# A change to a kernel

A Trainium2 kernel in raw Bass. Each change is traced through the code before it is run; then its result is given, and at the end why.

## The inputs

From the reference program:

~~~python
D_MODEL = 2048
BATCH = 1
SEQ = 256
DEPTH = 1
HEAD_DIM = 128
GRID_W = 64
Q_BLOCK = 128
A_Q_HEADS = 8
A_KV_HEADS = 2
A_GROUP = A_Q_HEADS // A_KV_HEADS
B_HEADS = 8
WIN_ROWS_MAX = 8
WIN_COLS = 16
A_WIDTH = A_Q_HEADS * HEAD_DIM
B_WIDTH = B_HEADS * HEAD_DIM
MIX_WIDTH = A_WIDTH + B_WIDTH
A_KV_WIDTH = A_KV_HEADS * HEAD_DIM
IN_WIDTH = A_WIDTH + 2 * A_KV_WIDTH + 3 * B_WIDTH
D_FF = 4 * D_MODEL
PLE_DIM = 256
ROPE_THETA = 10000.0
ROPE_AXIS_DIM = HEAD_DIM // 2
NORM_EPS = 1e-6
CTX_LEN = 256
D_CONV = D_MODEL // 2
CONV_WIDTH = 31
CONV_PAD = (CONV_WIDTH - 1) // 2
D_HGRN = D_MODEL // 2
HGRN_HEAD_DIM = 128
HGRN_HEADS = D_HGRN // HGRN_HEAD_DIM
HGRN_CHUNK = 64
D_FF_2 = 4 * D_MODEL
N_MOD = 6
EPS = 1e-6
D_IN = 5 * D_HGRN + 2 * D_CONV + 2 * D_MODEL
_drawn_inputs = setup_inputs
def setup_inputs(seed=0):
    out = dict(first_inputs(seed))
    for name, value in second_inputs(seed + 1).items():
        if name != "x":
            out[name + "_2"] = value
    return out
def setup_inputs(seed=0):
    import zlib
    import numpy as np
    out = dict(_drawn_inputs(seed))
    spreads = {}
    factors = {'q_norm': 3.73,
     'k_norm': 3.203,
     'pre_ple_norm': 5.635,
     'ctx_2': 8.0,
     'c_ctx_2': 8.0,
     'b_mod_2': 3.637,
     'norm_pre_mix_2': 5.952,
     'norm_post_mix_2': 7.9,
     'norm_pre_mlp_2': 6.643,
     'norm_post_mlp_2': 7.849,
     'conv_dw_b_2': 64.0,
     'conv_ln_g_2': 64.0,
     'conv_ln_b_2': 200.0,
     'hgrn_lb_logits_2': 8.0,
     'hgrn_norm_g_2': 8.0}
    for name, (base, spread) in spreads.items():
        noise = np.random.default_rng([zlib.crc32(name.encode()), seed]).standard_normal(out[name].shape)
        drawn = base * np.exp(spread * noise) if base else spread * noise
        out[name] = __import__('jax').numpy.asarray(drawn.astype(out[name].dtype))
    for name, factor in factors.items():
        out[name] = (out[name] * factor).astype(out[name].dtype)
    return out
~~~

## The kernel

This version passes the check below. Parts that the changes do not touch are left out, as marked.

~~~python
from contextlib import ExitStack
import numpy as np
import concourse.bass as bass
from concourse import mybir
ALU = mybir.AluOpType
ACT = mybir.ActivationFunctionType
F32 = mybir.dt.float32
F32R = mybir.dt.float32r
I8 = mybir.dt.int8
AX_X = mybir.AxisListType.X
P = 128
T = 256
TH = T // P
D = 2048
KT = D // P
NCH = 512
HD = 128
# ... lines 18 to 25 left out
EPS = 1e-6
# ... lines 27 to 30 left out
NSLOT = 4
X_PARTS = [(0, 1), (1, 2), (2, 4), (4, 8)]
N_WARM = 11
NMOD = 6
# ... lines 35 to 38 left out
COL = {}
# ... lines 40 to 45 left out
STACK = 4
# ... lines 47 to 51 left out
MODS = ["normc", "norm3", "norm4"]
NORMS = ["norm0", "norm1", "norm2"] + MODS
POSTS = ["post0", "post1", "post2", "post3", "post4"]
def turned_inputs(a):
    def by_column(name):
        v = np.asarray(a[name], np.float32).reshape(-1)
        if name in ("c_2", "c_ctx_2"):
            return np.repeat(v.reshape(-1, ROWS_OF).T, STACK, axis=0)
        return v.reshape(-1, P).T
    columns = np.concatenate([by_column(name) for name, _ in VECS], 1)
    assert columns.shape == (P, NCOL)
    turned = {"x_turned": a["x"][0].reshape(T, KT, P).transpose(2, 1, 0),
# ... lines 64 to 70 stand in the diff
    t = np.arange(T)
    n = HD // 4
    freq = (np.float32(10000.0) ** (-np.arange(n, dtype=np.float32) / np.float32(n))).astype(np.float32)
# ... lines 74 to 88 left out
    split = []
# ... lines 90 to 102 left out
        for th in range(TH):
# ... lines 104 to 114 left out
def build(nc, I, out):
    ctx = ExitStack()
    with ctx:
# ... lines 118 to 120 left out
        def at(name, shape, dt, offset):
            size = int(np.prod(shape[1:])) * (1 if dt == I8 else 4)
            assert offset + size <= limit, (name, offset + size, limit)
            return nc.alloc_sbuf_tensor_at(name, shape, dt, offset=offset)
# ... lines 125 to 131 left out
        K = 1024
        raw = sb("raw", [P, NSLOT, 2, NCH], F32)
        whi_at = cursor[0]
        whi = sb("whi", [P, NSLOT, 2, NCH], F32R)
        wlo_at = cursor[0]
        wlo = sb("wlo", [P, NSLOT, 2, NCH], F32R)
        xhi_at = cursor[0]
        xhi = sb("xhi", [P, KT, T], F32R)
        xlo_at = cursor[0]
        xlo = sb("xlo", [P, KT, T], F32R)
        hhi_at = cursor[0]
        hhi = sb("hhi", [P, KT, T], F32R)
        hlo_at = cursor[0]
        hlo = sb("hlo", [P, KT, T], F32R)
        res_at = cursor[0]
        res = sb("res", [P, TH, D], F32)
# ... lines 148 to 151 left out
        mcol = sb("mcol", [P, 5, KT], F32)
        modT = sb("modT", [P, NMOD * KT], F32)
# ... lines 154 to 159 left out
        tcol = sb("tcol", [P, 2, 2, T], F32)
        stat = sb("stat", [P, 128], F32)
# ... lines 162 to 169 left out
        xs = at("xs", [P, TH, D], F32, work_at + 16 * K)
        yrow = at("yrow", [P, TH, D], F32, work_at)
        gbc = at("gbc", [P, D], F32, work_at + 32 * K)
        rrow = at("rrow", [P, TH, NCH], F32, work_at + 32 * K)
        sqrow = at("sqrow", [P, TH, NCH], F32, work_at + 36 * K)
        erow = at("erow", [P, TH, D], F32, work_at + 16 * K)
        trow = at("trow", [P, TH, D], F32, work_at + 16 * K)
        tjunk = at("tjunk", [P, D], F32, work_at + 32 * K)
        cjunk = at("cjunk", [P, D], F32, hhi_at)
        gbc1 = at("gbc1", [P, D], F32, hlo_at)
        gbc2 = at("gbc2", [P, D], F32, work_at)
        y3row = at("y3row", [P, TH, NCH], F32, xhi_at)
# ... lines 182 to 190 stand in the diff
        pturned = at("pturned", [P, PLE // P, T], F32, work_at + 56 * K)
        xturned = at("xturned", [P, KT, T], F32, hhi_at)
        xjunk = [at("xjunk0", [P, D], F32, work_at + 4 * K), at("xjunk1", [P, D], F32, work_at + 22 * K)]
        MSLOT = 4
# ... lines 195 to 250 left out
        hidden_blocks = nc.dram_tensor("hidden_blocks", (P, STACK, TH * STACK * BLK), F32, kind="Internal").ap()
# ... lines 252 to 265 left out
        ps = ctx.enter_context(nc.psum_tensor("ps", [P, 8, NCH], F32))
        TB = [4, 5]
        MB = 6
        landed = [sem(f"landed{i}") for i in range(NSLOT)]
        hi_done = sem("hi_done")
        lo_done = sem("lo_done")
        pe_done = sem("pe_done")
        acc_free = sem("acc_free")
        t_done = sem("t_done")
        t_free = sem("t_free")
        t_hi = sem("t_hi")
        x_lo = sem("x_lo")
# ... lines 278 to 314 left out
        ms_done = sem("ms_done")
        rstd_done = sem("rstd_done")
        mcol_done = sem("mcol_done")
        lb_diff = sem("lb_diff")
        lb_exp = sem("lb_exp")
        ht_done = sem("ht_done")
        ht_out = sem("ht_out")
        lb_out = sem("lb_out")
        ht_in = sem("ht_in")
# ... lines 324 to 384 left out
        S = {}
# ... lines 386 to 389 left out
            S["res", k] = sem(f"res_{k}")
# ... lines 391 to 394 left out
            S["sq", k] = sem(f"sq_{k}")
        S["y", "post2"] = sem("y_post2")
        y2_sum = sem("y2_sum")
        yx_sum = sem("yx_sum")
        half_done = sem("half_done")
# ... lines 400 to 408 left out
        SS, SQ = 52, 120
        Y2, YX, X2 = 96, 104, 112
# ... lines 411 to 414 left out
        PART_LOADS = D // (2 * ROWS_OF)
        NSB = DFF // D
        plan = {}
# ... lines 418 to 438 left out
        MODQ, MOD_AT, SUM_AT, RED_AT = [], {}, {}, {}
        UNITS, UNIT_END = [], []
        n_ops = 0
        for name, c0, per in MOD_PLAN:
# ... lines 443 to 465 left out
        def mix_slots(table, first, n, f):
            def run(qs):
                return lambda: [f(q) for q in (qs if isinstance(qs, list) else [qs])]
            at_slot = {8 * c + u: qs for (name, c), row in table.items() if name == "mix" for u, qs in row.items()}
            return {u: run(at_slot[first + u]) for u in range(n) if first + u in at_slot}
        def merge(*extras):
            out = {}
            for e in extras:
                for u, f in e.items():
                    out.setdefault(u, []).append(f)
# ... lines 476 to 481 stand in the diff
        def place(table):
            out = {}
            for a, f in table.items():
                out.setdefault(a // 8, {})[a % 8] = f
            return out
        def slots(table, first, n=8):
            return {s - first: f for s, f in table.items() if first <= s < first + n}
# ... lines 489 to 492 left out
        TG = {}
# ... lines 494 to 500 left out
        def by_blocks(k, i, c):
            return c < 3 and (k == "mlp2" and i != 1)
# ... lines 503 to 529 left out
            def chunk(w, p, col, n=8, s=0, extra=()):
                for u in range(n):
                    load(w[:, u, :, bass.ds(col, NCH)], p + u, s + u)
                    if u in extra:
                        extra[u]()
# ... lines 535 to 610 left out
        def _(act):
            def split(p, s):
                if isinstance(p, int) and p >= n_pieces:
                    return
                act.wait_ge(landed[s % NSLOT], (p - s % NSLOT) * 4 + 16)
                if not (isinstance(p, int) and p < NSLOT):
                    act.wait_ge(pe_done, p - (NSLOT - 1))
                nc.scalar.activation(whi[:, s % NSLOT], raw[:, s % NSLOT], ACT.Copy).then_inc(hi_done, 1)
            def chunk(p, evac=None, n=8, s=0, extra=(), held=0):
                for u in range(n):
                    if u in extra:
                        extra[u]()
                    if u < n - held:
                        split(p + (3 + u), s + 3 + u)
                if evac:
                    act.wait_ge(pe_done, p + n)
                    evac()
# ... lines 628 to 737 left out
            def psum_squares(k, c, g):
                for th in range(TH):
                    ins = nc.scalar.activation(erow[:, th, c * NCH:(c + 1) * NCH], ps[:, bank(g) + th], ACT.Square,
                                               accum_out=stat[:, SS + 4 * th + c:SS + 4 * th + c + 1])
                ins.then_inc(S["sq", k], 1)
# ... lines 743 to 758 left out
            def norm1_square():
                act.wait_ge(S["res", "post0"], 4)
                nc.scalar.activation(yrow[:, 0], res[:, 0], ACT.Square, accum_out=stat[:, 0:1]).then_inc(ss_done, 1)
            def mlp(k, u0, scale, extras):
                p0, g0 = plan[k]
                t0 = TG[k][0]
                for i in range(NSB):
                    for j, (kind, c) in enumerate(SEQ):
                        g = g0 + len(SEQ) * i + j
                        def blocks_out(c=j - 1, i=i):
                            n = VIA.index((k, i, c))
                            act.wait_ge(ht_done, n + 1)
                            act.dma_start(hidden_blocks, hturned[:].rearrange("p g t k b -> p g (t k b)")).then_inc(ht_out, 16)
                        def blocks_in(c=j - 1, i=i):
                            n = VIA.index((k, i, c))
                            act.wait_ge(ht_out, 16 * (n + 1))
                            act.wait_ge(t_free, t0 + 8 * i + 2 * c)
                            for g in range(STACK):
                                src = bass.AP(hidden_blocks.tensor, g * TH * STACK * BLK,
                                              [[STACK * TH * STACK * BLK, BLK], [BLK * STACK * TH * STACK * BLK, STACK], [1, TH * STACK * BLK]])
                                act.dma_start(hgather[BLK * g:BLK * (g + 1)].rearrange("p i t k b -> p i (t k b)"), src).then_inc(ht_in, 16)
                        def blocks_high(c, i):
                            n = VIA.index((k, i, c))
                            act.wait_ge(ht_in, 16 * STACK * (n + 1))
                            for th in range(TH):
                                nc.scalar.activation(hhi[:, 4 * c:4 * c + 4, th * P:(th + 1) * P].rearrange("p k (i b) -> p k i b", b=BLK),
                                                     hgather[:, :, th].rearrange("p i k b -> p k i b"), ACT.Copy).then_inc(t_hi, 1)
# ... lines 786 to 791 left out
                        def relu(c=c, i=i, g=g):
                            act.wait_ge(sq_done, i * 8 + (2 * (u0 + c) + 2))
                            if scale and i == 0 and c == 0:
                                act.wait_ge(rstd_done, RMS["norm1"] + 1)
                            for th in range(TH):
                                ins = nc.scalar.activation(rrow[:, th], ps[:, bank(g) + th], ACT.Relu,
                                                           scale=stat[:, 8 + th:9 + th] if scale else 1.0)
                            ins.then_inc(acc_free, 1)
                        evac = relu if kind == "U" else evac_to(yrow, c * NCH, g) if i == 0 else None
# ... lines 801 to 807 stand in the diff
            def context_in():
                act.wait_ge(spill, 16)
                act.dma_start(trow[:], rows_of(I["ctx_2"][0])).then_inc(ctx_in, 16)
            def context_square(th):
                act.wait_ge(ctx_in, 16)
                act.wait_ge(ss_done, 2 * WHOLE["normc"] + th)
                nc.scalar.activation(tjunk[:], trow[:, th], ACT.Square, accum_out=stat[:, th:th + 1]).then_inc(ss_done, 1)
# ... lines 815 to 817 left out
            def mod_high(k, g, dst, gain, shift):
                t0 = TG[k][0]
# ... lines 820 to 824 left out
                for j in range(2):
                    kt = 2 * g + j
                    ins = nc.scalar.activation(tcol[:, g % 2, j], ps[:, TB[(t0 + g) % 2], j * T:(j + 1) * T], ACT.Identity,
                                               scale=gain[:, kt:kt + 1], bias=shift[:, kt:kt + 1])
# ... lines 829 to 1149 left out
            def row_squares(th):
                act.wait_ge(reload, 32)
                act.wait_ge(merged, 4)
                if th:
                    act.wait_ge(S["sq", "norm4"], th)
                nc.scalar.activation(x2junk[:], res[:, th], ACT.Square, accum_out=stat[:, X2 + th:X2 + th + 1]).then_inc(S["sq", "norm4"], 1)
            def scaled_squares(c):
                act.wait_ge(acc_free, g0 + c + 3)
                if c:
                    act.wait_ge(y2_sum, c if c < 3 else 4)
                for th in range(TH):
# ... lines 1161 to 1186 stand in the diff
                    act.wait_ge(S["sq", "post4"], c)
                for th in range(TH):
                    ins = nc.scalar.activation(ojunk[:, th], yrow[:, th, c * NCH:(c + 1) * NCH], ACT.Square,
# ... lines 1190 to 1198 stand in the diff
                act.wait_ge(last_sum, th + 1)
                nc.scalar.activation(ojunk[:, th], yrow[:, th, 3 * NCH:], ACT.Square, accum_out=stat[:, SS + 4 * th + 3:SS + 4 * th + 4])\
                    .then_inc(last_sq, 1)
        @block.tensor
        def _(pe):
            def turn(t, parts):
                if t >= 2:
                    pe.wait_ge(t_free, t - 1)
                for c, src in parts:
                    ins = nc.tensor.transpose(ps[:, TB[t % 2], c:c + P], src, ident)
                ins.then_inc(t_done, 1)
            def norm_turn(k, g, xs=xs):
                turn(TG[k][0] + g, [(j * T + th * P, xs[:, th, (2 * g + j) * P:(2 * g + j + 1) * P])
                                    for j in range(2) for th in range(TH)])
            def chunk(p, g, hi, lo, n=8, s=0, par=None, inserts=None, tokens=None):
                par = g if par is None else par
                pe.wait_ge(acc_free, g + 1)
                for u in range(n):
# ... lines 1217 to 1219 left out
                    def products(m, a, b):
                        for th in range(TH):
                            for k in range(2):
                                kt = 2 * u + k
                                ins = nc.tensor.matmul(ps[:, bank(par) + th], a[:, kt, th * P:(th + 1) * P],
                                                       b[:, (s + u) % NSLOT, k], start=(kt == 0 and m == 0),
                                                       stop=(kt == 2 * n - 1 and m == 2))
                        return ins
                    if high_ready:
                        high_ready()
                    pe.wait_ge(hi_done, p + (u + 1))
                    products(0, hi, whi)
                    if low_ready:
                        low_ready()
# ... lines 1234 to 1240 stand in the diff
                        kt = 2 * u + k
                        ins = nc.tensor.matmul(ps[:, bank(g) + th], a[:, kt, th * P:(th + 1) * P], b[:, u % NSLOT, k],
                                               start=kt == 0 and m == 0, stop=kt == KT - 1 and m == 2)
                    return ins
                for u in range(8 - NSLOT):
                    pe.wait_ge(hi_done, p + u + 1)
                    for th in range(TH):
                        products(u, th, 0, hi, whi)
                    for th in range(TH):
                        products(u, th, 1, lo, whi)
                    pe.wait_ge(lo_done, p + u + 1)
# ... lines 1252 to 1257 stand in the diff
                    pe.wait_ge(lo_done, p + u + 1)
                    ins = products(u, 0, 2, hi, wlo)
                ins.then_inc(half_done, 1)
                for u in range(8 - NSLOT, 8):
                    products(u, 1, 0, hi, whi)
                    products(u, 1, 1, lo, whi)
                    products(u, 1, 2, hi, wlo).then_inc(pe_done, 1)
            def high_of(k, u):
                return lambda: pe.wait_ge(t_hi, TG[k][1] + u + 1)
# ... lines 1267 to 1356 left out
            for c in range(4):
                chunk(p0 + c, g0 + c, hhi, hlo, n=1, s=c,
                      inserts={2: {0: lambda: [turn1(0), turn1(1)]}, 3: {0: lambda: turn1(2)}}.get(c, {}))
# ... lines 1360 to 1363 left out
            def mlp(k, u0, extras, first):
                p0, g0 = plan[k]
                t0 = TG[k][0]
                for i in range(NSB):
                    for j, (kind, c) in enumerate(SEQ):
                        def turn_hidden(c=SEQ[j - 1][1], i=i):
                            pe.wait_ge(sq_done, i * 8 + (2 * (u0 + c) + 4))
                            for h in range(2):
# ... lines 1372 to 1377 left out
                                ins.then_inc(t_done, 1 + (skipped(k, i, c) if c == 3 and h == 0 else 0))
                        def hidden(u, i=i):
                            m = i * 8 + (u // 2 * 2 + 2 if by_blocks(k, i, u // 2) else u + 1)
# ... lines 1381 to 1386 stand in the diff
                        chunk(p0 + 8 * n, g0 + n, *st,
                              inserts=merge(extras.get(n, {}), {3: turn_hidden} if 1 <= j <= 4 and not by_blocks(k, i, j - 1) else {}, sum_inserts(k, n)),
                              tokens=first if n == 0 else {u: hidden(u) for u in range(8)} if kind == "D" and c == 0 else {})
                for f in sum_inserts(k, len(SEQ) * NSB).values():
                    f()
            def context_turn(g):
                pe.wait_ge(S["xn", "normc"], 1)
                pe.wait_ge(S["xm", "normc"], 1)
# ... lines 1395 to 1526 left out
                def parts(hh, d, th):
                    c, c2 = (2 * pair + hh) * HD, (pair % 2 * 2 + hh) * HD
                    return rows5r[:, RF + d, th, c:c + HD], LFR[pair // 2][:, d, th, c2:c2 + HD]
# ... lines 1530 to 1628 left out
            for c in range(4):
                chunk(p0 + 4 * c, g0 + c, hhi[:, HH:KT], hlo[:, HH:KT], n=4,
                      inserts=merge(slots(ho_slots, 4 * c, 4), mix_slots(SUM_AT, 16 + 4 * c, 4, mod_turn)),
                      tokens={} if c else {u: (high_of("o2", u), low_of("o2", u)) for u in range(4)})
            p0, g0 = plan["wo2"]
            def wo_rest(u):
                for g in {2: (6,), 3: (7,)}.get(u, ()):
                    y_turn(g)
# ... lines 1637 to 1656 stand in the diff
            def step(ins):
                steps[0] += 1
                ins.then_inc(dve_step, 1)
                dve.wait_ge(dve_step, steps[0])
            def split(p, s):
                if isinstance(p, int) and p >= n_pieces:
                    return
                dve.wait_ge(hi_done, p + 1)
                nc.vector.tensor_tensor(wlo[:, s % NSLOT], raw[:, s % NSLOT], whi[:, s % NSLOT].bitcast(F32), ALU.subtract)\
                    .then_inc(lo_done, 1)
# ... lines 1667 to 1675 left out
            def plain_low(k, g, gain, hi, lo):
                t0, h0 = TG[k]
                dve.wait_ge(t_hi, h0 + g + 1)
                for j in range(2):
                    kt = 2 * g + j
# ... lines 1681 to 1831 left out
            def chunk_mean_square(k, at):
                dve.wait_ge(S["sq", k], 4)
                step(nc.vector.tensor_reduce(stat[:, 0:2], stat[:, at:at + 8].rearrange("p (h c) -> p h c", c=4), AX_X, ALU.add))
                nc.vector.tensor_scalar(stat[:, 4:6], stat[:, 0:2], 1.0 / D, EPS, ALU.mult, ALU.add).then_inc(ms_done, 1)
# ... lines 1836 to 1846 left out
            def post_res(k, row, c):
                dve.wait_ge(rstd_done, RMS[k] + 1)
                cs = slice(c * NCH, (c + 1) * NCH)
                for th in range(TH):
                    ins = nc.vector.scalar_tensor_tensor(out=res[:, th, cs], in0=row[:, th, cs], scalar=stat[:, 8 + th:9 + th],
                                                         in1=res[:, th, cs], op0=ALU.mult, op1=ALU.add)
                ins.then_inc(S["res", k], 1)
# ... lines 1854 to 1874 left out
            def mlp(k, u0, extras):
                p0, g0 = plan[k]
                t0, h0 = TG[k]
                for i in range(NSB):
                    for j, (kind, c) in enumerate(SEQ):
# ... lines 1880 to 1885 left out
                        def blocks_low(c, i):
                            for th in range(TH):
                                dve.wait_ge(t_hi, i * 8 + (h0 + 2 * c + th + 1))
                                cs = slice(th * P, (th + 1) * P)
                                nc.vector.tensor_tensor(hlo[:, 4 * c:4 * c + 4, cs].rearrange("p k (i b) -> p k i b", b=BLK),
                                                        hgather[:, :, th].rearrange("p i k b -> p k i b"),
                                                        hhi[:, 4 * c:4 * c + 4, cs].rearrange("p k (i b) -> p k i b", b=BLK).bitcast(F32),
                                                        ALU.subtract).then_inc(t_free, 1)
                        def turned(c=SEQ[j - 1][1], i=i):
                            for h in range(2):
                                dve.wait_ge(t_hi, i * 8 + (h0 + 2 * c + h + 1))
                                kt = 4 * c + 2 * h
                                nc.vector.tensor_tensor(hlo[:, kt:kt + 2], ps[:, TB[(t0 + h) % 2]].rearrange("p (a b) -> p a b", a=2),
                                                        hhi[:, kt:kt + 2].bitcast(F32), ALU.subtract).then_inc(t_free, 1)
                        def down(c=c, g=g0 + n):
                            for th in range(TH):
                                y = yrow[:, th, c * NCH:(c + 1) * NCH]
                                ins = nc.vector.tensor_tensor(y, ps[:, bank(g) + th], y, ALU.add)
                            ins.then_inc(acc_free, 1)
# ... lines 1905 to 1911 stand in the diff
                dve.wait_ge(m_red, n_ctx_units)
                nc.vector.tensor_tensor(modT[:, 0:NX], mps[:, 0:NX, 0], bmod[:, 0:NX], ALU.add)
                nc.vector.tensor_tensor(modT1[:], mps[:, 0:NX, 1], bmod[:, 0:NX], ALU.add).then_inc(mod_out, 1)
            def mod_gain(n, part, c, gain):
                nc.vector.scalar_tensor_tensor(out=mcol[:, n], in0=(modT1 if c else modT)[:, part * KT:(part + 1) * KT], scalar=1.0, in1=col(gain),
                                               op0=ALU.add, op1=ALU.mult).then_inc(mcol_done, 1)
# ... lines 1918 to 1941 left out
                nc.vector.tensor_scalar(dst[:, 1], src[:, 1], stat[:, 9:10], None, ALU.mult).then_inc(S["xm", k], 1)
            def mod_low(k, g, hi, lo):
                dve.wait_ge(t_hi, TG[k][1] + g + 1)
                nc.vector.tensor_tensor(lo[:, 2 * g:2 * g + 2], tcol[:, g % 2], hi[:, 2 * g:2 * g + 2].bitcast(F32), ALU.subtract)\
                    .then_inc(x_lo, 1)
# ... lines 1947 to 1975 left out
                nc.vector.tensor_tensor(res[:, :, cs], res[:, :, cs], yrow[:, :, cs], ALU.add).then_inc(S["res", "post1"], 1)
# ... lines 1977 to 2167 left out
            def y_low(g):
                t0, h0 = TG["y"]
# ... lines 2170 to 2188 left out
            def row_mean_square():
                dve.wait_ge(S["sq", "norm4"], TH)
# ... lines 2191 to 2244 stand in the diff
                nc.vector.tensor_tensor(mcol[:, 4], modT[:, NM:], col("norm_post_mlp_2"), ALU.mult).then_inc(mcol_done, 1)
            def post4_gain(c):
                dve.wait_ge(S["sq", "post4"], c + 1)
                dve.wait_ge(gb_out, 32)
                cs = slice(c * NCH, (c + 1) * NCH)
# ... lines 2250 to 2262 stand in the diff
                dve.wait_ge(last_sum, th + 1)
                nc.vector.tensor_tensor(y3row[:, th], y, gbc4[:, cs], ALU.mult).then_inc(S["yg", "post4"], 1)
                dve.wait_ge(S["sq", "post4"], 3)
                dve.wait_ge(last_sq, th + 1)
                step(nc.vector.tensor_reduce(stat[:, th:th + 1], stat[:, SS + 4 * th:SS + 4 * th + 4], AX_X, ALU.add))
                nc.vector.tensor_scalar(stat[:, 4 + th:5 + th], stat[:, th:th + 1], 1.0 / D, EPS, ALU.mult, ALU.add).then_inc(ms_done, 1)
            def last_rows(th):
                dve.wait_ge(rstd_done, RMS["post4"] + 1 + th)
# ... lines 2271 to 2280 left out
        def _(pool):
            half = stat[:, 64:80]
# ... lines 2283 to 2287 left out
            def rstd(k):
                pool.wait_ge(ms_done, RMS[k] + 1)
                nc.gpsimd.tensor_tensor(stat[:, 8:10], stat[:, 4:6], stat[:, 64:66], ALU.pow).then_inc(rstd_done, 1)
# ... lines 2291 to 2349 left out
            nc.gpsimd.tensor_tensor(stat[:, 50:52], stat[:, 48:50], stat[:, 64:66], ALU.pow).then_inc(ln_pow, 1)
            keys(1)
# ... lines 2352 to 2363 stand in the diff
                nc.gpsimd.tensor_tensor(stat[:, 8 + th:9 + th], stat[:, 4 + th:5 + th], half[:, 0:1], ALU.pow).then_inc(rstd_done, 1)
INPUTS = ["x", "p", "pre_mix_norm", "w_in", "q_norm", "k_norm", "rel_pos_bias", "w_o", "post_mix_norm", "pre_mlp_norm",
# ... lines 2366 to 2376 left out
    I = {name: nc.dram_tensor(name, a.shape, mybir.dt.from_np(a.dtype), kind="ExternalInput").ap()
         for name, a in arrays.items()}
# ... lines 2379 to 2382 left out
~~~

## The check

Each version is built for the chip and then run in the instruction-level simulator with its race detector on. The run must end, and the outputs must be finite and agree with the reference within bounds. A version can fail by a data race, a semaphore race, a deadlock, NaN or inf, wrong values, a read of memory that it has not written, or a refusal by the build. The simulator fills memory that was never written with NaN and refuses most reads of bytes that still belong to an earlier tile.

## Change 1, to the kernel above

~~~diff
--- before.py
+++ after.py
@@ -64,7 +64,7 @@
               "p_turned": a["p"][0, 0].reshape(T, PLE // P, P).transpose(2, 1, 0),
               "gain_columns": columns[:, 0:KT], "vector_columns": columns[:, KT:]}
     return {k: np.ascontiguousarray(v) for k, v in turned.items()}
-ROOTS = ["norm0", "post0", "norm1", "normc", "post1", "norm2", "post2", "norm3", "post3", "norm4", "post4"]
+ROOTS = ["norm0", "post0", "norm1", "normc", "post1", "norm2", "post2", "norm3", "post3", "norm4", "post3b", "norm4b", "post4"]
 RMS = {k: n for n, k in enumerate(ROOTS)}
 WHOLE = {k: n for n, k in enumerate(("norm0", "norm1", "normc", "post1", "norm2"))}
 def shape_constants():
@@ -182,9 +182,9 @@
         gbc4 = at("gbc4", [P, D], F32, work_at + 16 * K)
         ojunk = at("ojunk", [P, TH, NCH], F32, work_at + 24 * K)
         sig = at("sig", [P, TH, NCH], F32, tcol_at)
-        yjunk = at("yjunk", [P, TH, NCH], F32, xlo_at)
-        djunk = at("djunk", [P, TH, NCH], F32, xlo_at + 4 * K)
-        x2junk = at("x2junk", [P, D], F32, xlo_at + 8 * K)
+        yjunk = at("yjunk", [P, TH, NCH], F32, xlo_at + 8 * K)
+        djunk = at("djunk", [P, TH, NCH], F32, xlo_at + 12 * K)
+        x2junk = at("x2junk", [P, D], F32, xlo_at)
         rjunk = at("rjunk", [P, TH, NCH], F32, work_at + 44 * K)
         crow = at("crow", [P, TH, D], F32, xhi_at)
         hrow = at("hrow", [P, TH, D], F32, xlo_at)
@@ -476,6 +476,8 @@
             return {u: (lambda fs=fs: [f() for f in fs]) for u, fs in out.items()}
         def bank(g):
             return 2 * (g % 2)
+        HALF_ROWS = [(0, 0), (0, 1), (1, 0), (1, 1), (0, 2), (1, 2), (0, 3), (1, 3)]
+        HALF_OF = {th_c: q for q, th_c in enumerate(HALF_ROWS)}
         EBANK = (4, 0)
         def ctx_group(c):
             return plan["ctx"][1] + c if c < 4 else plan["ctxb"][1] + c - 4
@@ -801,7 +803,7 @@
                         chunk(p0 + 8 * (len(SEQ) * i + j), evac,
                               extra=merge(extras.get(len(SEQ) * i + j, {}), {} if j < 1 or j > 4 else
                                           {3: blocks_out, 6: blocks_in} if by_blocks(k, i, j - 1) else {TURN_U: turned},
-                                          {1: lambda i=i, j=j: blocks_high(j - 2, i)} if 2 <= j <= 4 and by_blocks(k, i, j - 2) else {}))
+                                          {3: lambda i=i, j=j: blocks_high(j - 2, i)} if 2 <= j <= 4 and by_blocks(k, i, j - 2) else {}))
             def embedding_out():
                 act.wait_ge(acc_free, plan["mlp1"][1] + 2)
                 act.dma_start(e_scratch, erow[:]).then_inc(spill, 16)
@@ -1161,26 +1163,49 @@
                     ins = nc.scalar.activation(yjunk[:, th], yrow[:, th, c * NCH:(c + 1) * NCH], ACT.Square,
                                                accum_out=stat[:, Y2 + 4 * th + c:Y2 + 4 * th + c + 1])
                 ins.then_inc(y2_sum, 1)
-            def last_squares(g):
-                act.wait_ge(y2_sum, 3)
-                for th, (count, done) in enumerate(((0, y2_sum), (7, S["sq", "post3"]))):
-                    if count:
-                        act.wait_ge(yx_sum, count)
-                    nc.scalar.activation(erow[:, th, 3 * NCH:], ps[:, bank(g) + th], ACT.Square,
-                                         accum_out=stat[:, SS + 4 * th + 3:SS + 4 * th + 4]).then_inc(done, 1)
-            def norm4_row(c):
-                act.wait_ge(rstd_done, RMS["norm4"] + 1)
-                act.wait_ge(S["res", "post3"], c + 1)
-                cs = slice(c * NCH, (c + 1) * NCH)
-                nc.scalar.activation(xs[:, 0, cs], res[:, 0, cs], ACT.Copy, scale=stat[:, 10:11]).then_inc(S["xn", "norm4"], 1)
+            last_wo = g0 + 3
+            def half_squares(th):
+                if th:
+                    act.wait_ge(pe_done, plan["mlp2"][0])
+                else:
+                    act.wait_ge(half_done, 1)
+                nc.scalar.activation(erow[:, th, 3 * NCH:], ps[:, bank(last_wo) + th], ACT.Square,
+                                     accum_out=stat[:, SS + 4 * th + 3:SS + 4 * th + 4]).then_inc(S["sq", "post3"], 1)
+            def half_scaled_squares(th):
+                act.wait_ge(yx_sum, 7 + 2 * th)
+                act.wait_ge(y2_sum, 3 + th)
+                ins = nc.scalar.activation(yjunk[:, th], yrow[:, th, 3 * NCH:], ACT.Square, accum_out=stat[:, Y2 + 4 * th + 3:Y2 + 4 * th + 4])
+                ins.then_inc(acc_free if th else y2_sum, 1)
+            def half_high(q):
+                th, c = HALF_ROWS[q]
+                t0 = TG["norm4"][0]
+                if q == 0:
+                    act.wait_ge(mcol_done, 4)
+                act.wait_ge(t_done, t0 + q + 1)
+                if q >= 2:
+                    act.wait_ge(x_lo, 8 * MODS.index("norm4") + q - 1)
+                slot = tcol[:, q % 2].rearrange("p a b -> p (a b)").rearrange("p (k t) -> p k t", t=P)
+                for j in range(4):
+                    kt = 4 * c + j
+                    ins = nc.scalar.activation(slot[:, j], ps[:, TB[(t0 + q) % 2], j * P:(j + 1) * P], ACT.Identity,
+                                               scale=mcol[:, 2, kt:kt + 1], bias=modT[:, 3 * KT + kt:3 * KT + kt + 1])
+                ins.then_inc(t_free, 1)
+                act.wait_ge(t_free, t0 + q + 1)
+                nc.scalar.activation(xhi[:, 4 * c:4 * c + 4, th * P:(th + 1) * P], slot, ACT.Copy).then_inc(t_hi, 1)
             wo_slots = {1: lambda: y_high(4), 2: lambda: y_high(5), 4: lambda: y_high(6), 5: lambda: y_high(7),
                         10: lambda: row_squares(0), 14: lambda: row_squares(1),
                         **{8 * c + 12: (lambda c=c: scaled_squares(c)) for c in range(3)}}
             for c in range(4):
-                chunk(p0 + 8 * c, lambda c=c, g=g0 + c: psum_squares("post3", c, g) if c < 3 else last_squares(g), extra=slots(wo_slots, 8 * c))
-            scaled_squares(3)
-            norm4_row(0)
-            norm4_row(1)
+                chunk(p0 + 8 * c, (lambda c=c, g=g0 + c: psum_squares("post3", c, g)) if c < 3 else None, extra=slots(wo_slots, 8 * c),
+                      held=3 if c == 3 else 0)
+            half_squares(0)
+            half_scaled_squares(0)
+            for u in range(3):
+                split(plan["mlp2"][0] + u, u)
+            half_squares(1)
+            half_high(0)
+            half_scaled_squares(1)
+            half_high(1)
             def post4_squares(c):
                 act.wait_ge(acc_free, plan["mlp2"][1] + len(SEQ) * NSB - 4 + c + 3)
                 if c:
@@ -1190,9 +1215,7 @@
                                                accum_out=stat[:, SS + 4 * th + c:SS + 4 * th + c + 1])
                 ins.then_inc(S["sq", "post4"], 1)
             last = 8 * (len(SEQ) * NSB - 4)
-            high4 = lambda g: mod_high("norm4", g, xhi, mcol[:, 2], modT[:, 3 * KT:4 * KT])
-            mlp("mlp2", 16, False, place({0: lambda: [high4(0), high4(1)], 1: lambda: [norm4_row(2), high4(2)], 2: lambda: [norm4_row(3), high4(3)],
-                                          **{g: (lambda g=g: high4(g + 1)) for g in range(3, 7)},
+            mlp("mlp2", 16, False, place({1: lambda: [half_high(2), half_high(3)], **{q - 2: (lambda q=q: half_high(q)) for q in range(4, 8)},
                                           142: lambda: gate_column_out(1, 5), 150: lambda: gate_row_in(1, gbc4),
                                           **{last + 8 * c + 10: (lambda c=c: post4_squares(c)) for c in range(3)}}))
             for th in range(TH):
@@ -1234,7 +1257,7 @@
                     products(1, lo, whi)
                     pe.wait_ge(lo_done, p + (u + 1))
                     products(2, hi, wlo).then_inc(pe_done, 1)
-            def last_chunk(p, g, hi, lo):
+            def last_chunk(p, g, hi, lo, inserts=None):
                 pe.wait_ge(acc_free, g + 1)
                 def products(u, th, m, a, b):
                     for k in range(2):
@@ -1252,6 +1275,8 @@
                     products(u, 0, 2, hi, wlo)
                     products(u, 1, 2, hi, wlo).then_inc(pe_done, 1)
                 for u in range(8 - NSLOT, 8):
+                    if inserts and u in inserts:
+                        inserts[u]()
                     pe.wait_ge(hi_done, p + u + 1)
                     products(u, 0, 0, hi, whi)
                     products(u, 0, 1, lo, whi)
@@ -1381,6 +1406,9 @@
                             return (lambda: pe.wait_ge(t_hi, TG[k][1] + m)), (lambda: pe.wait_ge(t_free, t0 + m))
                         st = (xhi, xlo) if kind == "U" else (hhi, hlo)
                         n = len(SEQ) * i + j
+                        if k == "mlp2" and n == 0:
+                            first_by_halves(p0, g0, *st)
+                            continue
                         if k == "mlp2" and n == len(SEQ) * NSB - 1:
                             last_chunk(p0 + 8 * n, g0 + n, *st)
                             continue
@@ -1637,20 +1665,51 @@
                 pe.wait_ge(t_free, TG["y"][0] + u + 1)
             chunk(p0, g0, hhi, hlo, inserts=mix_slots(SUM_AT, 32, 8, mod_turn),
                   tokens={u: (high_of("y", u), lambda u=u: wo_rest(u)) for u in range(8)})
-            for c in range(1, 4):
+            for c in (1, 2):
                 chunk(p0 + 8 * c, g0 + c, hhi, hlo, inserts=mix_slots(SUM_AT, 32 + 8 * c, 8, mod_turn))
-            def norm4_turn(g):
-                pe.wait_ge(S["xn", "norm4"], g // 2 + 1)
-                pe.wait_ge(S["xm", "norm4"], g // 2 + 1)
-                norm_turn("norm4", g, xs)
-            norm4_turn(0)
-            norm4_turn(1)
-            def mlp2_rest(u):
-                if u + 2 < 8:
-                    norm4_turn(u + 2)
-                pe.wait_ge(x_lo, 16 + u + 1)
-            mlp("mlp2", 16, {},
-                {u: (high_of("norm4", u), lambda u=u: mlp2_rest(u)) for u in range(8)})
+            last_chunk(p0 + 24, g0 + 3, hhi, hlo, inserts=mix_slots(SUM_AT, 56, 8, mod_turn))
+            assert all(u >= 8 - NSLOT for u in mix_slots(SUM_AT, 56, 8, mod_turn))
+            def half_turn(q):
+                th, c = HALF_ROWS[q]
+                pe.wait_ge(S["xm", "norm4"], q + 1)
+                turn(TG["norm4"][0] + q, [(j * P, xs[:, th, (4 * c + j) * P:(4 * c + j + 1) * P]) for j in range(4)])
+            def first_by_halves(p, g, hi, lo):
+                pe.wait_ge(acc_free, g + 1)
+                def products(u, th, m, a, b):
+                    for k in range(2):
+                        kt = 2 * u + k
+                        ins = nc.tensor.matmul(ps[:, bank(g) + th], a[:, kt, th * P:(th + 1) * P], b[:, u % NSLOT, k],
+                                               start=kt == 0 and m == 0, stop=kt == KT - 1 and m == 2)
+                    return ins
+                def parts(u, halves):
+                    q = max(HALF_OF[th, u // 2] for th in halves)
+                    pe.wait_ge(t_hi, TG["norm4"][1] + q + 1)
+                    pe.wait_ge(hi_done, p + u + 1)
+                    for th in halves:
+                        products(u, th, 0, hi, whi)
+                    pe.wait_ge(x_lo, 8 * MODS.index("norm4") + q + 1)
+                    for th in halves:
+                        products(u, th, 1, lo, whi)
+                    pe.wait_ge(lo_done, p + u + 1)
+                    for th in halves:
+                        ins = products(u, th, 2, hi, wlo)
+                    if 1 in halves:
+                        ins.then_inc(pe_done, 1)
+                half_turn(0)
+                half_turn(1)
+                for u in range(NSLOT):
+                    parts(u, (0,))
+                    if u >= 2:
+                        half_turn(u)
+                for u in range(NSLOT):
+                    parts(u, (1,))
+                    if u != 2:
+                        half_turn({0: 4, 1: 5, 3: 6}[u])
+                for u in range(NSLOT, 8):
+                    parts(u, (0, 1))
+                    if u == NSLOT:
+                        half_turn(7)
+            mlp("mlp2", 16, {}, None)
         @block.vector
         def _(dve):
             steps = [0]
@@ -1905,7 +1964,7 @@
                         chunk(p0 + 8 * n, down if kind == "D" and i and (k == "mlp1" or n < len(SEQ) * NSB - 1) else None,
                               extra=merge(extras.get(n, {}), mod_totals(k, n), mod_extra(k, n, mod_product),
                                           {} if j < 1 or j > 4 else {2: blocks_turned} if by_blocks(k, i, j - 1) else {TURN_U: turned},
-                                          {1: lambda i=i, j=j: blocks_low(j - 2, i)} if 2 <= j <= 4 and by_blocks(k, i, j - 2) else {}))
+                                          {3: lambda i=i, j=j: blocks_low(j - 2, i)} if 2 <= j <= 4 and by_blocks(k, i, j - 2) else {}))
             NM, NP, NX = 5 * KT, 4 * KT, 2 * KT
             bmod = col("b_mod_2", NMOD * KT)
             def mod_of_mixer():
@@ -2191,54 +2250,87 @@
                 nc.vector.tensor_scalar(stat[:, X2 + 2:X2 + 4], stat[:, X2:X2 + 2], 1.0 / D, None, ALU.mult).then_inc(dve_step, 1)
                 steps[0] += 1
             def post3_gain(c):
-                if c < 3:
-                    dve.wait_ge(S["sq", "post3"], c + 1)
+                dve.wait_ge(S["sq", "post3"], c + 1)
                 if c == 0:
                     dve.wait_ge(gb_out, 16)
                     dve.wait_ge(reload, 32)
                     dve.wait_ge(merged, 4)
                 cs = slice(c * NCH, (c + 1) * NCH)
                 b = bank(g0 + c)
-                if c < 3:
-                    nc.vector.tensor_tensor(yrow[:, :, cs], ps[:, b:b + 2], gbc[:, cs].unsqueeze(1).to_broadcast([P, TH, NCH]),
-                                            ALU.mult).then_inc(acc_free, 1)
-                else:
-                    nc.vector.tensor_tensor(yrow[:, 1, cs], ps[:, b + 1], gbc[:, cs], ALU.mult).then_inc(yx_sum, 1)
-                    dve.wait_ge(y2_sum, 4)
-                    nc.vector.tensor_tensor(yrow[:, 0, cs], ps[:, b], gbc[:, cs], ALU.mult).then_inc(acc_free, 1)
-                    chunk_mean_square("post3", SS)
+                nc.vector.tensor_tensor(yrow[:, :, cs], ps[:, b:b + 2], gbc[:, cs].unsqueeze(1).to_broadcast([P, TH, NCH]),
+                                        ALU.mult).then_inc(acc_free, 1)
                 if c:
-                    dve.wait_ge(yx_sum, 2 * c + (c == 3))
+                    dve.wait_ge(yx_sum, 2 * c)
                 dve.wait_ge(acc_free, g0 + c + 3)
                 for th in range(TH):
                     nc.vector.tensor_tensor_reduce(out=djunk[:, th], in0=res[:, th, cs], in1=yrow[:, th, cs], scale=1.0, scalar=0.0,
                                                    op0=ALU.mult, op1=ALU.add,
                                                    accum_out=stat[:, YX + 4 * th + c:YX + 4 * th + c + 1]).then_inc(yx_sum, 1)
-            def norm4_mean_square():
-                r, q, d, a, b = stat[:, 8:10], stat[:, 116:118], stat[:, 118:120], stat[:, 88:90], stat[:, 90:92]
-                dve.wait_ge(yx_sum, 9)
-                dve.wait_ge(y2_sum, 5)
-                step(nc.vector.tensor_reduce(stat[:, 116:120], stat[:, Y2:Y2 + 16].rearrange("p (h c) -> p h c", c=4), AX_X, ALU.add))
-                dve.wait_ge(rstd_done, RMS["post3"] + 1)
+            last_cols = slice(3 * NCH, D)
+            def half_gain(th):
+                if th:
+                    dve.wait_ge(pe_done, plan["mlp2"][0])
+                else:
+                    dve.wait_ge(half_done, 1)
+                dve.wait_ge(S["sq", "post3"], 4 + th)
+                nc.vector.tensor_tensor(yrow[:, th, last_cols], ps[:, bank(g0 + 3) + th], gbc[:, last_cols], ALU.mult).then_inc(yx_sum, 1)
+                step(nc.vector.tensor_reduce(stat[:, th:th + 1], stat[:, SS + 4 * th:SS + 4 * th + 4], AX_X, ALU.add))
+                nc.vector.tensor_scalar(stat[:, 4 + th:5 + th], stat[:, th:th + 1], 1.0 / D, EPS, ALU.mult, ALU.add).then_inc(ms_done, 1)
+            def half_dot(th):
+                dve.wait_ge(yx_sum, 7 + 2 * th)
+                nc.vector.tensor_tensor_reduce(out=djunk[:, th], in0=res[:, th, last_cols], in1=yrow[:, th, last_cols], scale=1.0, scalar=0.0,
+                                               op0=ALU.mult, op1=ALU.add,
+                                               accum_out=stat[:, YX + 4 * th + 3:YX + 4 * th + 4]).then_inc(yx_sum, 1)
+            def half_mean_square(th):
+                r, q, d, a, b = (stat[:, n + th:n + th + 1] for n in (8, 116, 118, 88, 90))
+                dve.wait_ge(yx_sum, 8 + 2 * th)
+                if th:
+                    dve.wait_ge(acc_free, g0 + 6)
+                else:
+                    dve.wait_ge(y2_sum, 4)
+                step(nc.vector.tensor_reduce(q, stat[:, Y2 + 4 * th:Y2 + 4 * th + 4], AX_X, ALU.add))
+                step(nc.vector.tensor_reduce(d, stat[:, YX + 4 * th:YX + 4 * th + 4], AX_X, ALU.add))
+                dve.wait_ge(rstd_done, RMS["post3b" if th else "post3"] + 1)
                 step(nc.vector.tensor_tensor(a, q, r, ALU.mult))
                 step(nc.vector.scalar_tensor_tensor(out=b, in0=d, scalar=2.0, in1=a, op0=ALU.mult, op1=ALU.add))
                 step(nc.vector.scalar_tensor_tensor(out=a, in0=b, scalar=1.0 / D, in1=r, op0=ALU.mult, op1=ALU.mult))
-                step(nc.vector.tensor_tensor(b, a, stat[:, X2 + 2:X2 + 4], ALU.add))
-                nc.vector.tensor_scalar(stat[:, 4:6], b, 0.0, EPS, ALU.max, ALU.add).then_inc(ms_done, 1)
-            def norm4_row(c):
-                post_res("post3", yrow, c)
-                dve.wait_ge(rstd_done, RMS["norm4"] + 1)
-                dve.wait_ge(S["res", "post3"], c + 1)
+                step(nc.vector.tensor_tensor(b, a, stat[:, X2 + 2 + th:X2 + 3 + th], ALU.add))
+                nc.vector.tensor_scalar(stat[:, 4 + th:5 + th], b, 0.0, EPS, ALU.max, ALU.add).then_inc(ms_done, 1)
+            def half_row(q):
+                th, c = HALF_ROWS[q]
                 cs = slice(c * NCH, (c + 1) * NCH)
-                nc.vector.tensor_scalar(xs[:, 1, cs], res[:, 1, cs], stat[:, 11:12], None, ALU.mult).then_inc(S["xm", "norm4"], 1)
+                nc.vector.scalar_tensor_tensor(out=res[:, th, cs], in0=yrow[:, th, cs], scalar=stat[:, 8 + th:9 + th],
+                                               in1=res[:, th, cs], op0=ALU.mult, op1=ALU.add).then_inc(S["res", "post3"], 1)
+                dve.wait_ge(rstd_done, RMS["norm4b" if th else "norm4"] + 1)
+                dve.wait_ge(S["res", "post3"], q + 1)
+                nc.vector.tensor_scalar(xs[:, th, cs], res[:, th, cs], stat[:, 10 + th:11 + th], None, ALU.mult).then_inc(S["xm", "norm4"], 1)
+            def half_low(q):
+                th, c = HALF_ROWS[q]
+                dve.wait_ge(t_hi, TG["norm4"][1] + q + 1)
+                ks = slice(4 * c, 4 * c + 4)
+                slot = tcol[:, q % 2].rearrange("p a b -> p (a b)").rearrange("p (k t) -> p k t", t=P)
+                nc.vector.tensor_tensor(xlo[:, ks, th * P:(th + 1) * P], slot, xhi[:, ks, th * P:(th + 1) * P].bitcast(F32), ALU.subtract)\
+                    .then_inc(x_lo, 1)
             wo_slots = {1: lambda: y_low(4), 2: lambda: y_low(5), 4: lambda: y_low(6), 5: lambda: y_low(7), 20: row_mean_square, 31: norm4_gain}
             for c in range(4):
-                chunk(p0 + 8 * c, lambda c=c: post3_gain(c), extra=merge(slots(wo_slots, 8 * c), mix_slots(RED_AT, 32 + 8 * c, 8, mod_total),
+                chunk(p0 + 8 * c, (lambda c=c: post3_gain(c)) if c < 3 else None, held=3 if c == 3 else 0, extra=merge(slots(wo_slots, 8 * c), mix_slots(RED_AT, 32 + 8 * c, 8, mod_total),
                                                                                              mix_slots(MOD_AT, 32 + 8 * c, 8, mod_product)))
-            norm4_mean_square()
-            norm4_row(0)
-            norm4_row(1)
-            low4 = lambda g: mod_low("norm4", g, xhi, xlo)
+            m0 = plan["mlp2"][0]
+            half_gain(0)
+            half_dot(0)
+            half_mean_square(0)
+            half_row(0)
+            half_row(1)
+            split(m0, 0)
+            half_gain(1)
+            half_dot(1)
+            half_low(0)
+            half_mean_square(1)
+            split(m0 + 1, 1)
+            half_low(1)
+            half_row(2)
+            half_row(3)
+            split(m0 + 2, 2)
             def last_mods():
                 dve.wait_ge(m_red, len(UNITS))
                 step(nc.vector.tensor_tensor(modT[:, NM:], mps[:, NM:, 0], bmod[:, NM:], ALU.add))
@@ -2250,13 +2342,13 @@
                 nc.vector.tensor_tensor(yrow[:, :, cs], yrow[:, :, cs], gbc4[:, cs].unsqueeze(1).to_broadcast([P, TH, NCH]), ALU.mult)\
                     .then_inc(S["yg", "post4"], 1)
             last = 8 * (len(SEQ) * NSB - 4)
-            mlp("mlp2", 16, place({0: lambda: [low4(0), norm4_row(2)], 1: lambda: [low4(1), norm4_row(3)],
-                               **{g: (lambda g=g: low4(g)) for g in range(2, 8)}, 137: last_mods, **{last + 8 * c + 13: (lambda c=c: post4_gain(c)) for c in range(3)}}))
+            mlp("mlp2", 16, place({0: lambda: half_row(4), 1: lambda: [half_low(2), half_row(5), half_low(3)], 2: lambda: [half_row(6), half_low(4)],
+                               3: lambda: [half_row(7), half_low(5)], 4: lambda: half_low(6), 5: lambda: half_low(7), 137: last_mods, **{last + 8 * c + 13: (lambda c=c: post4_gain(c)) for c in range(3)}}))
             def last_half(th):
                 b = bank(plan["mlp2"][1] + len(SEQ) * NSB - 1) + th
                 y, cs = yrow[:, th, 3 * NCH:], slice(3 * NCH, D)
                 if th == 0:
-                    dve.wait_ge(half_done, 1)
+                    dve.wait_ge(half_done, 2)
                 else:
                     dve.wait_ge(pe_done, n_pieces)
                 nc.vector.tensor_tensor(y, ps[:, b], y, ALU.add).then_inc(last_sum, 1)
@@ -2352,12 +2444,13 @@
             for pair in range(NPAIR):
                 pool.wait_ge(on_ms, pair + 1)
                 nc.gpsimd.tensor_tensor(stat[:, 44:48], stat[:, 40:44], stat[:, 64:68], ALU.pow).then_inc(on_rstd, 1)
-            rstd("post3")
-            pool.wait_ge(ms_done, RMS["norm4"] + 1)
-            nc.gpsimd.tensor_tensor(stat[:, 10:12], stat[:, 4:6], stat[:, 64:66], ALU.pow).then_inc(rstd_done, 1)
+            for th in range(TH):
+                for at_col, k in ((8, ("post3", "post3b")), (10, ("norm4", "norm4b"))):
+                    pool.wait_ge(ms_done, RMS[k[th]] + 1)
+                    nc.gpsimd.tensor_tensor(stat[:, at_col + th:at_col + th + 1], stat[:, 4 + th:5 + th], half[:, 0:1], ALU.pow).then_inc(rstd_done, 1)
             for i in range(NSB):
                 mlp(i, "mlp2")
-            pool.wait_ge(rstd_done, RMS["norm4"] + 1)
+            pool.wait_ge(rstd_done, RMS["norm4b"] + 1)
             nc.gpsimd.tensor_tensor(stat[:, 12:14], stat[:, 10:12], stat[:, 64:66], ALU.pow).then_inc(half_set, 1)
             for th in range(TH):
                 pool.wait_ge(ms_done, RMS["post4"] + 1 + th)
~~~

### Trace

1. The diff, hunk by hunk.
- ROOTS gains "post3b" and "norm4b"; `RMS["post4"]` moves up by 2.
- yjunk, djunk and x2junk move inside xlo.
- HALF_ROWS and HALF_OF are added.
- ACT and later DVE: `blocks_high` and `blocks_low` move from slot 1 to slot 3.
- ACT: the wo2 tail becomes `half_squares`, `half_scaled_squares`, `half_high` and three held splits.
- PE: `last_chunk` takes inserts; `first_by_halves` and `half_turn` are new.
- DVE: `half_gain`, `half_dot`, `half_mean_square`, `half_row`, `half_low`; `half_done` waited at 2.
- Pool: four single-column pows.

2. ROOTS. DVE raises `ms_done` in the order half_gain(0), half_mean_square(0), half_gain(1), half_mean_square(1). The list order is post3, norm4, post3b, norm4b, and Pool's loop is the same. Column 4+th is rewritten by half_mean_square(th) only after `rstd_done` for post3 or post3b, so Pool has read it. This closes.

3. Junk buffers. xlo is 16 KiB and each c owns 4 KiB. x2junk (0–8K) is last written by `row_squares`, earlier on ACT than half_high(0), whose `t_hi` half_low(0) awaits. yjunk (8–12K) meets c=2, first written by half_low(4), whose `t_hi` follows half_scaled_squares(1) on ACT. djunk (12–16K) meets c=3 at half_low(6), after half_mean_square(1) waited for `yx_sum` 10. No overlap is open.

4. wo2 counts. `yx_sum`: 6 after c=2, then 7 and 8 (gain and dot of half 0), 9 and 10 (half 1). The waits 7+2·th and 8+2·th match. `y2_sum` is 3, then 4. `sq post3` is 3, 4, 5. `acc_free` reaches g0+5 from post3_gain(2) and g0+6 from half_scaled_squares(1), which waited for `yx_sum` 9, so both readers of those banks are finished. PE's first mlp2 group needs g0+5 and the second g0+6. `half_done` is 1 here and 2 at the end. Half 0's bank is read while PE fills the other bank, which the Trainium skill's PSUM page permits for different banks.

5. Does erow clash with xs, which has the same bytes at work+16K? half_row(0) runs after DVE waited for `sq post3` 4; half_row(7) after 5. Both cover the Square writes beneath them.

6. Held splits. ACT's lookahead is 3, and `held=3` leaves pieces m0..m0+2, issued later. split(m0) waits `pe_done` m0-3, met by the th=1 pass of `last_chunk`. DVE's `chunk` signature is left out, so its `held` cannot be checked. The assert on SUM_AT also depends on lines left out.

7. Can the first mlp2 chunk deadlock? PE: turns 0 and 1; th=0 for u=0..3 needs q=0 and 1, with turns 2 and 3 placed after u=2 and u=3. ACT slot 0 splits m0+3 (needs `pe_done` m0), and slot 1 runs half_high(2) and (3), needing `x_lo` 17 and 18. PE's th=1, u=0 needs q=2, `t_hi` +3 and `x_lo` 19; DVE slot 1 gives half_low(2). Then `pe_done` m0+1 releases split(m0+4). half_turn(4) needs `xm` 5, from half_row(4) in DVE slot 0. At u=4, q=5 needs half_low(5), in DVE slot 3. At u=6, q=7 needs turn 7, issued after u=4 with `xm` 8 from DVE slot 3. Everything proceeds.

8. tcol reuse. half_high(q) for q≥2 waits `x_lo` 16+q-1, that is, half_low(q-2). `t_free` rises once per q, and turn t waits t-1. This holds.

9. The slot move. `merge` appends functions in argument order. For j=2 in mlp2, i=0, the arguments are extras, then `{3: blocks_out, 6: blocks_in}` with c=1, then `{3: ... blocks_high(j - 2, i)}` with c=0. At slot 3 ACT therefore issues blocks_out(1) first and blocks_high(0) second. Before, blocks_high(0) ran at slot 1, ahead of blocks_out(1).

10. What went with that order? blocks_high(0) holds `act.wait_ge(ht_in, 16 * STACK * (n + 1))`, that is 64 for n=0: the arrival of the four DMAs by which blocks_in(0), at slot 6 of chunk j=1, reads `hidden_blocks`. blocks_out(1) holds only `act.wait_ge(ht_done, n + 1)`, that is 2, and then writes all of `hidden_blocks`, a single DRAM tensor. Between slot 6 of chunk 1 and slot 3 of chunk 2, ACT's printed lines are splits and a relu, and neither waits on `ht_in`.

11. Does `ht_done` carry the order instead? It comes from DVE's `blocks_turned` in slot 2. DVE formerly ran blocks_low(0) at slot 1, whose `t_hi` wait implied ACT's `ht_in`; now blocks_low(0) is at slot 3, after blocks_turned(1). The body of `blocks_turned` is left out. Protecting hturned takes only an `ht_out` wait, and `ht_out` says nothing about the reads by blocks_in. Sharing the ACT queue is no order either: the Trainium skill's DMA page states that completion is not FIFO per issuing engine and that the completion semaphore is the ordering to rely on. So on the printed lines blocks_out(1)'s write is unordered with blocks_in(0)'s reads. The same recurs at j=3 with c=2, and in every super-block with i≠1.

12. Does the move break anything at j=4? Only blocks_high(2) is at slot 3 there, and PE's u=4 waits on `t_hi`, issued without needing PE beyond u=1. TURN_U is left out.

13. Weighing. Counts and the half-row pipeline close. The open fault is the write of `hidden_blocks` against the previous block's reads, unordered on the printed lines on any schedule and reached in mlp2's third chunk. A wait on `ht_in` inside the unseen `blocks_turned` would close it. The forecast is a data race in DRAM.

Verdict before the run: it fails with a data race (chance of passing: 39 in 100).

### Result

The version failed with a data race.

~~~text
RaceCondition: Single-core race (core 0)
WRITE(hidden_blocks) without proper synchronization with prior op READ(hidden_blocks) that updates ht_in to 16, but this WRITE only waited on ht_in >= 0. Both are SDMA packets (numbered per (queue, engine) ring, over the whole run, in the order their producers registered them): prior is packets on HWDGE queue of Activation (qActDynamicHW) engines 0,1,2,3,4,5,6,7,8,9,10,11,12,13,14,15 (#21 on engine 0); current is packets on HWDGE queue of Activation (qActDynamicHW) engines 0,1,2,3,4,5,6,7,8,9,10,11,12,13,14,15 (#25 on engine 0): the two DMAs spray these bytes over their engines differently (or [cut]
Prior Instruction I-5882 : ACT DMACopy wait:S[t_free]>=101 out=[dt.float32@hgather_142_set:[[1024, 32], [256, 4], [1, 256]]] in=[dt.float32@hidden_blocks_set:[[1024, 32], [32768, 4], [1, 256]]] queue=qActDynamicHW mode=Copy oob_is_err=True cce_op=AluOpType.bypass single_packet=False ant_dge_precooked=True  update:S[ht_in]+=16
Current Instruction I-5906 : ACT DMACopy wait:S[ht_done]>=2 out=[dt.float32@hidden_blocks_set:[[1024, 128], [1, 1024]]] in=[dt.float32@hturned_141_set:[[1024, 128], [1, 1024]]] queue=qActDynamicHW mode=Copy oob_is_err=True cce_op=AluOpType.bypass single_packet=False ant_dge_precooked=True  update:S[ht_out]+=16
~~~

## Trying a fix

Steps 9 to 11 found this: I-5906 is blocks_out(1), waiting only for `ht_done` 2; I-5882 is a read of blocks_in(0), whose full `ht_in` count is 64. The message is cut after the spraying note. blocks_high must again precede slot 3's other work, on DVE likewise.

~~~diff
--- before.py
+++ after.py
@@ -802,7 +802,8 @@
                         evac = relu if kind == "U" else evac_to(yrow, c * NCH, g) if i == 0 else None
                         chunk(p0 + 8 * (len(SEQ) * i + j), evac,
-                              extra=merge(extras.get(len(SEQ) * i + j, {}), {} if j < 1 or j > 4 else
-                                          {3: blocks_out, 6: blocks_in} if by_blocks(k, i, j - 1) else {TURN_U: turned},
-                                          {3: lambda i=i, j=j: blocks_high(j - 2, i)} if 2 <= j <= 4 and by_blocks(k, i, j - 2) else {}))
+                              extra=merge(extras.get(len(SEQ) * i + j, {}),
+                                          {3: lambda i=i, j=j: blocks_high(j - 2, i)} if 2 <= j <= 4 and by_blocks(k, i, j - 2) else {},
+                                          {} if j < 1 or j > 4 else
+                                          {3: blocks_out, 6: blocks_in} if by_blocks(k, i, j - 1) else {TURN_U: turned}))
             def embedding_out():
                 act.wait_ge(acc_free, plan["mlp1"][1] + 2)
@@ -1964,6 +1965,6 @@
                         chunk(p0 + 8 * n, down if kind == "D" and i and (k == "mlp1" or n < len(SEQ) * NSB - 1) else None,
                               extra=merge(extras.get(n, {}), mod_totals(k, n), mod_extra(k, n, mod_product),
-                                          {} if j < 1 or j > 4 else {2: blocks_turned} if by_blocks(k, i, j - 1) else {TURN_U: turned},
-                                          {3: lambda i=i, j=j: blocks_low(j - 2, i)} if 2 <= j <= 4 and by_blocks(k, i, j - 2) else {}))
+                                          {3: lambda i=i, j=j: blocks_low(j - 2, i)} if 2 <= j <= 4 and by_blocks(k, i, j - 2) else {},
+                                          {} if j < 1 or j > 4 else {2: blocks_turned} if by_blocks(k, i, j - 1) else {TURN_U: turned}))
             NM, NP, NX = 5 * KT, 4 * KT, 2 * KT
             bmod = col("b_mod_2", NMOD * KT)
~~~

At slot 3, blocks_high(0) now waits for `ht_in` 64 before blocks_out(1) issues, and blocks_high(1) for 128 before blocks_out(2), so all four reads precede each write. No count changes, and the four reads are already queued at slot 6 before. The DVE swap matters only if TURN_U is 3. Left-out `blocks_turned` and TURN_U, and the later post4 tail that the first run never reached, remain the risk. Chance of passing: 75 in 100.

The patched version passed the check.

The run confirms that the patched order passes the check; it was not run on a chip. The patch cures the fault: the write now follows the `ht_in` wait again, and the slot 3 placement stays. It gives up the chance to issue `blocks_out` ahead of `blocks_high` and its two activations. The DVE swap rests on a guess at the left-out TURN_U, and no run tested it alone, so its need is not proven.

## Why change 1 failed

The rule that decides the case is from the Trainium skill's DMA page: nothing orders DMAs across the 16 engines, and the ordering available is the completion semaphore. Before the change, `blocks_high` stood at slot 1, so its wait on `ht_in` ran on ACT ahead of the next `blocks_out` and covered the reads for that write too.

Within one ring, that is one queue of one DMA engine, a later packet's write does come after an earlier packet's read. That does not order these two DMAs as a whole: the message says that they spray these bytes over their engines differently, and nothing is ordered across engines. On a chip a late read could therefore deliver block 1's bytes as block 0's (not run).

The trace in hindsight. The forecast before the run of the change was right. Steps 9 and 10 decided it, and both hold; step 11 drew the rule from the DMA page.

Step 11 left `blocks_turned` open as a possible cover. The message settles that, since the write had no counted wait on `ht_in` behind it. Step 6 left the `held` argument of DVE's `chunk` and the SUM_AT assert open. Both stand in the patched version, which passed, so they hold. Step 12 rests on SEQ and TURN_U, which are not printed; the patched version shows no deadlock there.

To carry over. When a block is moved later within a queue's slots, list the waits inside it and check which instructions, DMAs included, now issue ahead of it and relied on them. Here a DRAM buffer's overwrite relied on the `ht_in` wait inside its consumer.
